# A change to a kernel

A Trainium2 kernel in Tile. Each change is traced through the code before it is run; then its result is given, and at the end why.

## The inputs

From the reference program:

~~~python
D_MODEL = 1024
BATCH = 1
SEQ = 256
DEPTH = 2
HEAD_DIM = 64
GROUP_WIDTH = D_MODEL // 2
GROUP_HEADS = GROUP_WIDTH // HEAD_DIM
RW_HEADS = GROUP_HEADS
RW_DIM = GROUP_WIDTH
DECAY_LORA = 64
AAA_LORA = 64
GATE_LORA = 128
RW_GN_EPS = 64e-5
MLA_HEADS = GROUP_HEADS
MLA_NOPE = HEAD_DIM
MLA_ROPE = HEAD_DIM // 2
MLA_V = HEAD_DIM
MLA_Q_RANK = D_MODEL // 4
MLA_KV_RANK = D_MODEL // 8
FOX_HEADS = GROUP_HEADS
FOX_DIM = GROUP_WIDTH
MOBA_HEADS = GROUP_HEADS
MOBA_DIM = GROUP_WIDTH
MOBA_BLOCK = 256
MOBA_TOPK = 3
MOBA_Q_CHUNK = 32
Q_BLOCK = 128
ROPE_THETA = 10000.0
NORM_EPS = 1e-6
D_FF = 256 * ((8 * D_MODEL // 3 + 255) // 256)
N_EXPERTS = 8
TOP_K = 2
D_EXPERT = 7 * D_MODEL // 2
RW_SIZES = (RW_DIM, RW_DIM, RW_DIM, DECAY_LORA, AAA_LORA, GATE_LORA)
RW_COLS = sum(RW_SIZES)
MLA_SIZES = (MLA_Q_RANK, MLA_KV_RANK, MLA_ROPE)
IN0_COLS = RW_COLS + sum(MLA_SIZES)
FOX_SIZES = (FOX_DIM, FOX_DIM, FOX_DIM, FOX_HEADS)
FOX_COLS = sum(FOX_SIZES)
def setup_inputs(seed: int = 0) -> dict:
    key = jax.random.key(seed)
    ks = iter(jax.random.split(key, 40))
    D = D_MODEL
    def nrm(shape, scale):
        return scale * jax.random.normal(next(ks), shape, jnp.float32)
    def gain(n):
        return 1.0 + nrm((n,), 0.05)
    return {
        'x': nrm((BATCH, SEQ, D), 1.0),
        'norm_mix_0': gain(D),
        'w_in_0': nrm((D, IN0_COLS), D ** -0.5),
        'shift_mu_0': jax.random.uniform(next(ks), (RW_COLS,), jnp.float32, 0.2, 0.8),
        'rw_w0_0': jax.random.uniform(next(ks), (RW_DIM,), jnp.float32, -6.0, -1.0),
        'rw_w2_0': nrm((DECAY_LORA, RW_DIM), DECAY_LORA ** -0.5),
        'rw_a0_0': nrm((RW_DIM,), 0.1),
        'rw_a2_0': nrm((AAA_LORA, RW_DIM), AAA_LORA ** -0.5),
        'rw_g2_0': nrm((GATE_LORA, RW_DIM), GATE_LORA ** -0.5),
        'rw_kk_0': 0.85 + nrm((RW_DIM,), 0.05),
        'rw_ka_0': 1.0 + nrm((RW_DIM,), 0.05),
        'rw_rk_0': nrm((RW_HEADS, HEAD_DIM), 0.1),
        'rw_lnx_g_0': gain(RW_DIM),
        'rw_lnx_b_0': nrm((RW_DIM,), 0.02),
        'mla_qnorm_0': gain(MLA_Q_RANK),
        'mla_wuq_0': nrm((MLA_Q_RANK, MLA_HEADS * (MLA_NOPE + MLA_ROPE)), MLA_Q_RANK ** -0.5),
        'mla_kvnorm_0': gain(MLA_KV_RANK),
        'mla_wukv_0': nrm((MLA_KV_RANK, MLA_HEADS * (MLA_NOPE + MLA_V)), MLA_KV_RANK ** -0.5),
        'w_out_0': nrm((MIX0_OUT, D), MIX0_OUT ** -0.5),
        'norm_ffn_0': gain(D),
        'ffn_wg_0': nrm((D, D_FF), D ** -0.5),
        'ffn_wu_0': nrm((D, D_FF), D ** -0.5),
        'ffn_wd_0': nrm((D_FF, D), D_FF ** -0.5),
        'norm_mix_1': gain(D),
        'w_in_1': nrm((D, IN1_COLS), D ** -0.5),
        'fox_bf_1': 3.0 + nrm((FOX_HEADS,), 0.5),
        'w_out_1': nrm((MIX1_OUT, D), MIX1_OUT ** -0.5),
        'norm_ffn_1': gain(D),
        'router_1': nrm((D, N_EXPERTS), D ** -0.5),
        'moe_wg_1': nrm((N_EXPERTS, D, D_EXPERT), D ** -0.5),
        'moe_wu_1': nrm((N_EXPERTS, D, D_EXPERT), D ** -0.5),
        'moe_wd_1': nrm((N_EXPERTS, D_EXPERT, D), D_EXPERT ** -0.5),
        'final_norm': gain(D),
    }
def setup_inputs(seed=0):
    import zlib
    import numpy as np
    out = dict(_drawn_inputs(seed))
    spreads = {}
    factors = {'rw_lnx_b_0': 4.024, 'mla_qnorm_0': 3.06}
    for name, (base, spread) in spreads.items():
        noise = np.random.default_rng([zlib.crc32(name.encode()), seed]).standard_normal(out[name].shape)
        drawn = base * np.exp(spread * noise) if base else spread * noise
        out[name] = __import__('jax').numpy.asarray(drawn.astype(out[name].dtype))
    for name, factor in factors.items():
        out[name] = (out[name] * factor).astype(out[name].dtype)
    return out
~~~

## The kernel

This version passes the check below. Parts that the changes do not touch are left out, as marked.

~~~python
import math
from contextlib import ExitStack, contextmanager
import numpy as np
import concourse.bass as bass
import concourse.tile as tile
from concourse import mybir
from concourse.bass import ds
F32 = mybir.dt.float32
# ... lines 9 to 14 stand in the diff
AX = mybir.AxisListType
PSUM = bass.MemoryType.PSUM
S = 256
D = 1024
NH = 8
DFF = 2816
NFB = DFF // 128
NE = 8
DE = 3584
NFC = DE // 512
CDEC = -math.exp(-0.5)
NEG = -1.0e30
NWRAW = 6
NRAW2 = 7
NRAW3 = 1
# ... lines 30 to 35 stand in the diff
    c = {}
    same = p[:, None] // 64 == p[None, :] // 64
    c["onesbd"] = same.astype(f)
    i, t = p[:, None] % 64, p[None, :] % 64
    strict, incl = same & (i < t), same & (i <= t)
    c["gmask_b"] = np.concatenate([-strict.astype(f), incl.astype(f)], 1)
    c["gmask_k"] = np.concatenate([strict, incl], 1).astype(f)
    i, t = p[:, None], p[None, :]
    msk = [((i // (2 << lv) == t // (2 << lv)) & (i >> lv < t >> lv))[:, p >> lv & 1 == 1].astype(f) for lv in range(6)]
    def rope(dim):
        inv = (f(10000.0) ** (-np.arange(0, dim, 2, dtype=f) / f(dim))).astype(f)
        ang = np.arange(S, dtype=f)[:, None] * inv[None, :]
        co, si = np.cos(ang), np.sin(ang)
        r = np.concatenate([co, co, -si, si], 1).reshape(2, 128, 2 * dim)
        return np.ascontiguousarray(r.transpose(1, 0, 2).reshape(128, 4 * dim)).astype(f)
    c["rope32"] = rope(32)
    e4 = np.zeros((128, 256), f)
    for b in range(2):
        for x in range(2):
            e4[2 * b + x, b * 128 + x * 64:b * 128 + (x + 1) * 64] = 1.0
    c["e4"] = e4
# ... lines 57 to 64 stand in the diff
    r, o = {}, 0
    for k, v in c.items():
        r[k] = (o, v.shape[1])
        o += v.shape[1]
    return r, o
_COFF, NCST = _offsets(_CST)
_LOFF, NCSL = _offsets(_CSL)
# ... lines 72 to 74 left out
for _k, _n in (("mu", 14), ("w0", 4), ("a0", 4), ("kk", 4), ("ka", 4), ("rk", 4), ("lg", 4), ("lb", 4), ("bf", 1), ("nf", 8)):
# ... lines 76 to 78 left out
def build(tc, I, out, dbg=None, upto=99):
    with ExitStack() as es:
        _build(tc, tc.nc, es, I, out, dbg or {}, upto)
def _build(tc, nc, es, I, out, dbg, upto):
    const = es.enter_context(tc.tile_pool(name="const", bufs=1))
    wraw = es.enter_context(tc.tile_pool(name="wraw", bufs=NWRAW))
    whl = es.enter_context(tc.tile_pool(name="whl", bufs=3))
    small = es.enter_context(tc.tile_pool(name="small", bufs=2))
    def left(stack, name, bufs):
        return stack.enter_context(tc.tile_pool(name=name, bufs=bufs, reuse_waits="tile"))
    def right(stack, name, bufs):
        return stack.enter_context(tc.tile_pool(name=name, bufs=bufs, side="right", reuse_waits="tile"))
    big = {}
    def set_big(stack, bufs):
        big[0] = left(stack, "big", bufs)
# ... lines 94 to 96 left out
    def set_banks(stack, **counts):
        banks.clear()
        for t, n in counts.items():
            banks[t] = stack.enter_context(tc.tile_pool(name="ps_" + t, bufs=n, space=PSUM, reuse_waits="tile"))
    def ps(shape, name, tag="ps"):
        return banks[tag].tile(shape, F32, name=name, tag=tag)
    @contextmanager
    def in_order(start=None):
        traced = nc.cur_bb.bb.instructions
        start = len(traced) if start is None else start
        yield
        prev = {}
        for i in traced[start:]:
            if i.engine in (mybir.EngineType.PE, mybir.EngineType.Activation, mybir.EngineType.DVE):
# ... lines 111 to 117 left out
    def load_pieces(src, n, piece, mid=None):
        raws = []
        for j in range(0, n, piece):
            raw = wraw.tile([128, 1024], F32, name="raw", tag="raw")
            w = min(piece, n - j)
            nc.sync.dma_start(raw[:, :w], src[:, j:j + w])
            raws.append(raw[:, :w])
            if len(raws) == 2 and mid is not None:
                mid()
        return raws
    def stream(src, n, piece=1024):
        raws = load_pieces(src, n, piece)
# ... lines 130 to 132 left out
    def split_raw(raw):
        w = raw.shape[-1]
        hi = whl.tile([128, 1024], F32R, name="whi", tag="whi")
        lo = whl.tile([128, 1024], F32R, name="wlo", tag="wlo")
        split_to(hi[:, :w], lo[:, :w], raw)
        return hi[:, :w], lo[:, :w]
    def split_to(hi, lo, src):
        nc.scalar.copy(out=hi, in_=src)
        nc.vector.tensor_tensor(out=lo, in0=src, in1=hi.bitcast(F32), op=OP.subtract)
    def mm3(o, a, b, start, stop):
        nc.tensor.matmul(o, lhsT=a[0], rhs=b[0], start=start, stop=False)
        nc.tensor.matmul(o, lhsT=a[1], rhs=b[0], start=False, stop=False)
        nc.tensor.matmul(o, lhsT=a[0], rhs=b[1], start=False, stop=stop)
    h = const.tile([128, 2, D], F32, name="h")
    xv = I["x"].rearrange("(t p) d -> p t d", p=128)
    nc.sync.dma_start(h[:, 0], xv[:, 0])
    ident = const.tile([128, 128], F32, name="ident")
    csk = const.tile([128, NCSK], F32, name="csk")
    before = ExitStack()
    es.enter_context(before)
    bconst = before.enter_context(tc.tile_pool(name="bconst", bufs=1))
    vec = bconst.tile([128, NVEC], F32, name="vec")
    csl = bconst.tile([128, NCSL], F32, name="csl")
    def gain(k, n=D, t=None, o=0, eng=None):
        g = t if t is not None else b4([128, D], "gain")
        src = I[k]
        (eng or nc.gpsimd).dma_start(g[:, o:o + n],
                                     bass.AP(tensor=src.tensor, offset=src.offset, ap=[[0, 128], [1, n]]))
        return g
    def C(k):
        for offs, t in ((_COFF, cst), (_LOFF, csl), (_KOFF, csk)):
            if k in offs:
                o, n = offs[k]
                return t[:, o:o + n]
# ... lines 167 to 169 left out
    pair_ = const.tile([128, 2], F32, name="eps")
    eps, dummy = pair_[:, 0:1], pair_[:, 1:2]
    nc.vector.memset(eps, 1e-6)
    def preload(func, after=None):
        after = eps if after is None else after.bitcast(F32)
        nc.scalar.activation(dummy, after, func, bias=eps, scale=0.0)
    preload(AF.Sqrt)
# ... lines 177 to 182 stand in the diff
        nc.sync.dma_start(csk, I["csk"])
        t = pool.tile([128, 6, 64], F32, name="T")
        nc.sync.dma_start(t, I["cmask"].rearrange("p (a b) -> p a b", b=64))
        nc.gpsimd.tensor_copy(cmask, t)
# ... lines 187 to 192 stand in the diff
            self.t = [(alloc([128, 4, S], name + "h", F32R), alloc([128, 4, S], name + "l", F32R))
                      for _ in range(-(-n // 4))]
        def __call__(self, k, s=slice(None)):
            hi, lo = self.t[k // 4]
            return hi[:, k % 4, s], lo[:, k % 4, s]
        def four(self, q, s=slice(None)):
            hi, lo = self.t[q]
            return hi[:, :, s], lo[:, :, s]
    def tok(tb):
        return slice(tb * 128, (tb + 1) * 128)
    half = (slice(0, 512), slice(512, 1024))
    def rsqrt(y, x, t):
        nc.vector.tensor_scalar(t.bitcast(I32), x.bitcast(I32), 1, None, op0=OP.logical_shift_right)
        nc.vector.tensor_scalar(y.bitcast(I32), t.bitcast(I32), -1.0, float(0x5F3759DF), op0=OP.mult, op1=OP.add)
        for _ in range(3):
            nc.vector.scalar_tensor_tensor(t, y, -0.5, y, op0=OP.mult, op1=OP.mult)
            nc.vector.tensor_tensor(out=t, in0=t, in1=x, op=OP.mult)
            nc.vector.scalar_tensor_tensor(y, t, 1.5, y, op0=OP.add, op1=OP.mult)
    def rstd(tb, junk, mid=None):
        ss = small.tile([128, 2], F32, name="ss", bufs=4)
        for q in range(2):
            o = junk[:, half[q % (junk.shape[-1] // 512)]]
            nc.scalar.activation(o, h[:, tb, half[q]], AF.Square, accum_out=ss[:, q:q + 1])
        if mid is not None:
            mid()
        nc.vector.tensor_scalar(ss[:, 0:1], ss[:, 0:1], 1.0 / D, 1e-6, op0=OP.mult, op1=OP.add)
        rs = small.tile([128, 1], F32, name="rs", bufs=4)
        nc.scalar.activation(rs, ss[:, 1:2], AF.Sqrt, bias=ss[:, 0:1], scale=1.0 / D)
        if mid is None:
            nc.vector.reciprocal(rs, rs)
        return rs
    class Norm:
# ... lines 225 to 229 left out
        def scale(self, tb, q):
            c = half[q]
            nc.vector.scalar_tensor_tensor(self.t[tb][:, c], h[:, tb, c], self.rs, self.g[:, c],
                                           op0=OP.mult, op1=OP.mult)
        def transpose(self, tb, q, tag="ps"):
            pt = ps([128, 4, 128], "pt", tag)
            for k in range(4):
                kb = 4 * q + k
                nc.tensor.transpose(pt[:, k, :], self.t[tb][:, kb * 128:(kb + 1) * 128], ident)
            return pt
        def block(self, tb, q, tag="ps"):
            hi, lo = self.u.four(q, tok(tb))
            split_to(hi, lo, self.transpose(tb, q, tag))
    class First:
        def __init__(self, src, n, help_, mid=None):
            self.n, self.w, self.help = n, {}, help_
            self.raws = load_pieces(src, 8 * n, 2 * n, mid)
        def split(self, i):
            raw, n = self.raws[i], self.n
            hi = whl.tile([128, 1024], F32R, name="whi", tag="whi")[:, :2 * n]
            lo = whl.tile([128, 1024], F32R, name="wlo", tag="wlo")[:, :2 * n]
            nc.scalar.copy(out=hi, in_=raw)
            for eng, c in ((nc.vector, slice(0, n)), (self.help, slice(n, 2 * n))):
                eng.tensor_tensor(out=lo[:, c], in0=raw[:, c], in1=hi[:, c].bitcast(F32), op=OP.subtract)
            self.w[i] = hi, lo
        def run(self, N, sink, tag="ps", at=2):
            acc = [ps([128, self.n], "tp", tag) for _ in range(2)]
            for j, (i, tb) in enumerate(((0, 0), (1, 0), (2, 0), (0, 1), (1, 1), (2, 1), (3, 0), (3, 1))):
                if j == at:
                    for q in range(2):
                        N.block(1, q)
                if i not in self.w:
                    self.split(i)
                tok_step(acc, N.u, self.w[i], self.n, i, tb)
                if i == 3:
                    sink(tb, acc[tb])
    def ring_gain(k):
        return gain(k, t=wraw.tile([128, D], F32, name="raw", tag="raw"))
# ... lines 268 to 309 left out
    def attention(att, qT, kT, vtok, scale, res, tags):
        tS, tP, tO = tags
        sums = att.tile([128, 2, NH], F32, name="sums")
        ri = att.tile([128, 2, NH], F32, name="ri")
        y = [b4([128, NH, 64], "yt") for _ in range(2)]
        for hh in range(NH):
# ... lines 316 to 336 left out
            pt = ps([128, 384], "PT", tP)
            for b in range(3):
                nc.tensor.transpose(pt[:, b * 128:(b + 1) * 128], P[:, b * 128:(b + 1) * 128], ident)
            PT = att.tile([128, 384], F32, name="PTs")
# ... lines 341 to 356 left out
        for tb in range(2):
            pt = ps([128, 4, 128], "pt", tP)
# ... lines 359 to 365 left out
    def down_proj(src, nk, y, func=None, tag="acc", hook=(), ahead=0):
        sp = stream(src, nk * 1024)
# ... lines 368 to 375 left out
        for k, tb in steps:
# ... lines 377 to 392 left out
    def tok_step(acc, u, w, n, i, tb):
        for k in range(2):
            kb = 2 * i + k
# ... lines 396 to 398 left out
    def tok_proj(src, n, u, sink, tag="ps"):
        sp = stream(src, 8 * n, piece=2 * n)
        acc = [ps([128, n], "tp", tag) for _ in range(2)]
        w = {}
        for i, tb in ((0, 0), (1, 0), (0, 1), (1, 1), (2, 0), (2, 1), (3, 0), (3, 1)):
# ... lines 404 to 412 left out
    def col_proj(src, nb, m, u, sink):
        sp = stream(src, nb * 8 * m, piece=8 * m)
        for j in range(nb):
            wh, wl = sp(j)
# ... lines 417 to 422 left out
    def run(*gens):
        gens = list(gens)
        while gens:
            for g in list(gens):
                if next(g, "end") == "end":
                    gens.remove(g)
# ... lines 429 to 440 left out
    def rope(alloc, dst, src, tab, d, tb, nh):
        co = tab[:, tb, None, 0:d].to_broadcast([128, nh, d])
        a, b = (alloc("rope", nh * d).rearrange("p (h d) -> p h d", d=d) for _ in range(2))
        hd = d // 2
# ... lines 445 to 450 left out
    with ExitStack() as l0:
        set_banks(l0, ps=4, pp0=2, pp1=2)
# ... lines 453 to 469 left out
        N = Norm(g0, [b4([128, D], "un") for _ in range(2)], b4)
# ... lines 471 to 517 left out
        def gates():
# ... lines 519 to 527 left out
        def decay(b):
            L = b1("L")
# ... lines 530 to 565 left out
        Y, bonus, mv = {}, {}, {}
# ... lines 567 to 572 left out
        def pair(p):
# ... lines 574 to 612 left out
            X = rt.tile([128, 4, 128], F32, name="X")
# ... lines 614 to 633 left out
                g = ps([128, 4, 128], "X", pp)
# ... lines 635 to 643 left out
            rk = b1("rk")
            nc.vector.scalar_tensor_tensor(rk, r, V("rk", p), k2[p], op0=OP.mult, op1=OP.mult)
# ... lines 646 to 678 left out
                y_ = ps([128, 64], "Y", pp)
# ... lines 680 to 736 left out
        def lat_T():
            for tb in range(2):
                pt = ps([128, 3, 128], "pt")
# ... lines 740 to 743 left out
        def mla():
# ... lines 745 to 748 left out
            def heads_T(w, src):
                for g in range(2):
                    t = qkT[w, g] = b4([128, 4, S], "qkT")
                    for hp in range(2):
                        pt = ps([96, 2, 2, 128], "qkT")
# ... lines 754 to 838 left out
        hook = []
# ... lines 840 to 843 left out
        end = [finish(2, True), finish(3, True)]
# ... lines 845 to 857 left out
        N = Norm(ring_gain("norm_ffn_0"), *norm_tiles(u0))
# ... lines 859 to 862 left out
    with ExitStack() as l0:
        set_banks(l0, ps=4, acc=4)
# ... lines 865 to 868 left out
        held = {}
        def gu_tok_sink(i):
            def sink(tb, acc):
# ... lines 872 to 877 left out
                pt = ps([128, 4, 128], "pt")
# ... lines 879 to 898 left out
        wraw0 = right(es, "wraw0", NRAW0)
# ... lines 900 to 906 left out
        N = Norm(ring_gain("norm_mix_1"), *norm_tiles(l1, [t[:, tb] for tb in range(2)]))
        w1s = I["w_in_1"]
        hook = []
# ... lines 910 to 920 left out
    with l1:
        mp = right(l1, "fox", 1)
        set_banks(psl1, ps=4, S=2, P=1, O=1)
# ... lines 924 to 966 left out
        def v_sink(i):
            def sink(tb, acc):
                nc.scalar.copy(out=vts[i][:, tb].rearrange("p h v -> p (h v)"), in_=acc)
# ... lines 970 to 974 left out
        tab = C("rope64").rearrange("p (t d) -> p t d", t=2)
        def qk_sink(w):
            def sink(tb, acc):
                rr = rr_.tile([128, NH, 64], F32, name="rr")
                rope(lambda n, w: rr_.tile([128, w], F32, name=n, bufs=3), rr,
                     acc.rearrange("p (h d) -> p h d", d=64), tab, 64, tb, NH)
                rf = rr.rearrange("p h d -> p (h d)")
                def turned():
                    pt = ps([128, 4, 128], "pt")
                    for k in range(4):
                        nc.tensor.transpose(pt[:, k, :], rf[:, k * 128:(k + 1) * 128], ident)
                    t = tok(tb)
                    if w:
                        nc.scalar.copy(out=kT[:, :, t], in_=pt)
                    else:
                        zz = qz[1].rearrange("p (j i) s -> p j i s", i=2)
                        nc.scalar.copy(out=zz[0:64, :, 0, t], in_=pt[0:64])
                        nc.scalar.copy(out=zz[64:128, :, 1, t], in_=pt[64:128])
                due.append(turned)
            return sink
        ring = [wraw0] * NRAW0
        def load(src, eng=None):
            p = ring.pop(0)
            ring.append(p)
            if p is wraw:
                return stream(src, 2048)
            raw = a8([128, 2048], "mraw") if p is a8p else p.tile([128, 2048], F32, name="mraw", tag="mraw")
            (eng or nc.sync).dma_start(raw, src)
            return lambda i: split_raw(raw[:, i * 1024:(i + 1) * 1024])
        early = []
        def load_early():
            early.append(load(I["moe"][0, 0, len(early)]))
        yc, yd = [], []
        with in_order(mark):
            first.run(N, v_sink(0))
        load_early()
        load_early()
        run(col_proj(w1s[:, 0:64], 1, 8, u, f_sink))
        run(col_proj(w1s[:, 64:4160], 4, 128, u, q_sink))
        load_early()
        run(col_proj(w1s[:, 4160:8256], 4, 128, u, k_sink))
# ... lines 1016 to 1020 left out
    wraw2 = right(es, "wraw2", NRAW2)
    hook = []
    out_ = down_proj(I["w_out_1"], 8, lambda k, *a: yd[0](k - 4, *a) if k > 3 else yc[0](k, *a), AF.Sqrt, "ps", hook)
# ... lines 1024 to 1027 left out
    t = unp.tile([128, 2, D], F32, name="un")
    N = Norm(ring_gain("norm_ffn_1"), [t[:, tb] for tb in range(2)])
    for kb in range(8):
        nc.gpsimd.tensor_scalar(rw[:, kb, :], rw[:, kb, :], V("nf", kb), None, op0=OP.mult)
    rtp = right(es, "route", 1)
    lg = {0: ps([128, 2, NE], "lg", "O")}
    tT = a8([128, 2, 8, 128], "tT")
    rt = rtp.tile([128, 2, 5, NE], F32, name="route")
# ... lines 1036 to 1045 stand in the diff
            nc.tensor.transpose(pt[:, k, :], h[:, tb, (4 * q + k) * 128:(4 * q + k + 1) * 128], ident)
        copy(out=tT[:, tb, 4 * q:4 * q + 4], in_=pt)
    def logits(tb, ks):
        for kb in ks:
            nc.tensor.matmul(lg[tb][:, 0, :], lhsT=tT[:, tb, kb, :], rhs=rw[:, kb, :], start=kb == 0, stop=kb == 7)
    def gained(tb):
        for c in half:
            nc.gpsimd.tensor_tensor(out=N.t[tb][:, c], in0=h[:, tb, c], in1=N.g[:, c], op=OP.mult)
    def scaled(tb):
        for c in half:
            nc.scalar.activation(N.t[tb][:, c], N.t[tb][:, c], AF.Copy, scale=scales[tb])
        if tb:
# ... lines 1058 to 1070 stand in the diff
        nc.vector.scalar_tensor_tensor(rank[:, tb], mb[:, tb], -1024.0, r, op0=OP.mult, op1=OP.add)
    def slots1():
        scales[1] = rstd(1, junk, lambda: scaled(0))
        def between():
            nc.vector.reciprocal(scales[1], scales[1])
            scaled(1)
        top2(1, between)
        psl1.close()
        set_banks(es, ps=3, gu=2, hT=1, Y=2)
        yield
        rkp = ps([128, 2, NE], "rank")
        nc.tensor.matmul(rkp[:, 0, :], lhsT=onesb, rhs=mb[:, 0], start=True, stop=False)
        nc.tensor.matmul(rkp[:, 0, :], lhsT=trib, rhs=mb[:, 1], start=False, stop=True)
        nc.tensor.matmul(rkp[:, 1, :], lhsT=onesb, rhs=mb[:, 0], start=True, stop=False)
# ... lines 1085 to 1091 stand in the diff
        for tb in range(2):
            nc.scalar.activation(comb[:, tb], comb[:, tb], AF.Exp, scale=scales[tb])
        yield
        preload(AF.Silu, comb[:, 0, 0:1])
        nc.vector.tensor_tensor(out=comb, in0=comb, in1=mb, op=OP.mult)
# ... lines 1097 to 1110 stand in the diff
                                 start=tb == 0 and (k == 0 or late is None), stop=tb == 1 and (k == 3 or late is None))
            pts = {}
            pick(0)
            if late is None:
# ... lines 1115 to 1160 stand in the diff
                if not raws:
                    load_unit()
                    if not units:
                        gf[0] = gain("final_norm", t=wraw.tile([128, D], F32, name="raw", tag="raw"), eng=nc.sync)
                sp, i = raws.pop(0)
                ready.append(sp(i))
# ... lines 1167 to 1191 stand in the diff
                nc.tensor.transpose(pt[:, f, :], sgt[:, f * 128:(f + 1) * 128], ident)
            hi = mt.tile([128, 4, 128], F32R, name="mhh")
            lo = mt.tile([128, 4, 128], F32R, name="mhl")
# ... lines 1195 to 1212 stand in the diff
            for q in range(2):
                c = half[q]
                split_to(yh[:, c], yl[:, c], Y[q])
                yield
# ... lines 1217 to 1230 stand in the diff
            for _ in range(NRAW2):
                load_unit()
            load_unit(nc.gpsimd)
# ... lines 1234 to 1272 stand in the diff
            mark = len(nc.cur_bb.bb.instructions)
        if step == "first":
            gained(0)
            scales[0] = rstd(0, junk)
            last = n
        if n == last + 1 and PRE:
            next(moe)
        if step is None and n == last + 2:
            for q in range(2):
                turn(0, q, nc.scalar.copy)
    gained(1)
    if PRE > 1:
        next(moe)
    def keep_warm(n):
        t = ps([128, 512], "warm", "ps")
        for _ in range(n):
            nc.tensor.matmul(t, lhsT=onesb, rhs=onesb[:, None, :].to_broadcast([128, 4, 128]), start=True, stop=True)
    logits(0, range(4))
    keep_warm(1)
    turn(1, 0, nc.scalar.copy)
    turn(1, 1, nc.vector.tensor_copy)
# ... lines 1294 to 1296 left out
    lg[1] = ps([128, 1, NE], "lg", "S")
# ... lines 1298 to 1303 left out
    mt = left(es, "moet", 2)
    mo = left(es, "moe", 1)
    wraw3 = left(es, "wraw3", NRAW3)
# ... lines 1307 to 1313 left out
    def final():
        ot = [wraw.tile([128, D], F32, name="raw", tag="raw") for _ in range(2)]
        for tb in range(2):
            r = small.tile([128, 1], F32, name="rf", bufs=4)
            nc.scalar.activation(ot[tb], h[:, tb], AF.Square, accum_out=r)
            nc.scalar.activation(r, r, AF.Sqrt, bias=eps, scale=1.0 / D)
            nc.vector.reciprocal(r, r)
            for q in range(2):
                c = half[q]
                nc.vector.scalar_tensor_tensor(ot[tb][:, c], h[:, tb, c], r, gf[0][:, c], op0=OP.mult, op1=OP.mult)
                nc.sync.dma_start(ov[:, tb, c], ot[tb][:, c])
    with in_order(mark):
# ... lines 1326 to 1334 stand in the diff
    return w.reshape(k // 128, 128, n // m, m).transpose(1, 2, 0, 3).reshape(128, -1)
def _rows(w):
    k, n = w.shape
    return w.reshape(k // 128, 128, n).transpose(1, 0, 2).reshape(128, -1)
def layout(a):
    a = {k: np.asarray(v) for k, v in a.items()}
    f = np.float32
    w = a["w_in_0"]
    rk = [w[:, i * 512:(i + 1) * 512] for i in range(3)]
    blk = [w[:, 1536:1664], w[:, 1664:1792]]
    for i, b in ((1, 0), (1, 1), (0, 0), (2, 0), (0, 1), (2, 1), (1, 2), (1, 3), (0, 2), (2, 2), (0, 3), (2, 3)):
        blk.append(rk[i][:, b * 128:(b + 1) * 128])
    w_in_0 = np.concatenate([_cols(np.concatenate(blk, 1)), _rows(w[:, 1792:2208])], 1)
    lora = np.zeros((128, 1536), f)
# ... lines 1349 to 1351 left out
    vec = np.zeros((128, NVEC), f)
    def put(k, v, n):
        o = _VOFF[k][0]
        vec[:, o:o + n] = v.reshape(n, 128).T
    put("mu", a["shift_mu_0"], 14)
    for k, n in (("w0", "rw_w0_0"), ("a0", "rw_a0_0"), ("kk", "rw_kk_0"), ("ka", "rw_ka_0"), ("rk", "rw_rk_0"),
                 ("lg", "rw_lnx_g_0"), ("lb", "rw_lnx_b_0")):
        put(k, a[n].reshape(-1), 4)
# ... lines 1360 to 1363 left out
    gu = np.stack([wg.reshape(D, NFB, 128)[:, 4:], wu.reshape(D, NFB, 128)[:, 4:]], 2).reshape(D, -1)
    w = a["w_in_1"]
    w_in_1 = np.concatenate([_cols(w[:, 1536:1544], 8), _cols(w[:, 0:512]), _cols(w[:, 512:1024]), _rows(w[:, 1024:1536])]
                            + [_rows(w[:, 1544 + i * 512:1544 + (i + 1) * 512]) for i in range(3)], 1)
    moe = np.empty((NE, NFC, 6, 128, 2048), f)
    for i, n in enumerate(("moe_wg_1", "moe_wu_1")):
        v = a[n].reshape(NE, 2, 4, 128, NFC, 512).transpose(0, 4, 1, 3, 2, 5)
        moe[:, :, 2 * i:2 * i + 2] = v.reshape(NE, NFC, 2, 128, 2048)
    v = a["moe_wd_1"].reshape(NE, NFC, 2, 2, 128, D).transpose(0, 1, 2, 4, 3, 5)
    moe[:, :, 4:6] = v.reshape(NE, NFC, 2, 128, 2048)
    r = dict(x=a["x"].reshape(S, D), vec=vec, w_in_0=w_in_0, lora=lora,
             mla_w=np.concatenate([_rows(a["mla_wuq_0"]), a["mla_wukv_0"]], 1),
             w_out_0=_rows(np.concatenate([a["w_out_0"][512:], a["w_out_0"][:512]])), ffn_gu=np.concatenate([_rows(wg[:, :512]), _rows(wu[:, :512]), _cols(gu)], 1), ffn_d=_rows(a["ffn_wd_0"]), w_in_1=w_in_1,
             w_out_1=_rows(a["w_out_1"]), router=a["router_1"], moe=moe, cst=np.concatenate(list(_CST.values()), 1),
             csl=np.concatenate(list(_CSL.values()), 1), csk=np.concatenate(list(_CSK.values()), 1),
             ident=np.eye(128, dtype=f), cmask=_MSK, norm_mix_0=a["norm_mix_0"], norm_ffn_0=a["norm_ffn_0"], norm_mix_1=a["norm_mix_1"],
             norm_ffn_1=a["norm_ffn_1"], final_norm=a["final_norm"], mla_qnorm=a["mla_qnorm_0"],
             mla_kvnorm=a["mla_kvnorm_0"])
    return {k: np.ascontiguousarray(v) for k, v in r.items()}
def kernel(**inputs):
    import concourse.bacc as bacc
    from concourse.bass_utils import run_bass_kernel_spmd
    arrays = layout(inputs)
    nc = bacc.Bacc("TRN2", target_bir_lowering=False, num_devices=1)
    I = {k: nc.dram_tensor(f"in_{k}", v.shape, mybir.dt.from_np(v.dtype), kind="ExternalInput").ap()
         for k, v in arrays.items()}
    out = nc.dram_tensor("out", (S, D), F32, kind="ExternalOutput").ap()
    with tile.TileContext(nc) as tc:
        build(tc, I, out)
    r = run_bass_kernel_spmd(nc, [{f"in_{k}": v for k, v in arrays.items()}], core_ids=[0])
    return r.results[0]["out"].reshape(1, S, D)
~~~

## The check

Each version is built for the chip and then run in the instruction-level simulator with its race detector on. The run must end, and the outputs must be finite and agree with the reference within bounds. A version can fail by a data race, a semaphore race, a deadlock, NaN or inf, wrong values, a read of memory that it has not written, or a refusal by the build. The simulator fills memory that was never written with NaN and refuses most reads of bytes that still belong to an earlier tile. Tile gives a tile its slot at its first write; tiles of one tag take their slots in the order in which the code first writes them, while other ready work may be reordered; a deadlock over slots is found when the kernel is built. The race detector takes semaphore waits and drains, with what follows from them, as order. Queue order serves between TensorE's matmuls and transposes, except in the row-tile case below; on another engine it does not order a compute instruction's write after an earlier compute instruction's read, whatever the distance. It also counts as data races, when nothing orders them, two engines on one PSUM bank and 32-partition quadrant, reads included; two matmuls from different row tiles of one tiling mode into one bank and quadrant; and two Pool instructions in which different Q7 cores both read or both write the same 16 partitions, the cores being counted from each operand's start partition. A wait on an engine's compute instruction covers its earlier compute instructions. Most reads of SBUF or PSUM bytes last written under another tensor's name are refused, padding included.

## Change 1, to the kernel above

~~~diff
--- before.py
+++ after.py
@@ -9,6 +9,7 @@
 F32R = mybir.dt.float32r
 BF = mybir.dt.bfloat16
 I32 = mybir.dt.int32
+I16 = mybir.dt.int16
 U8 = mybir.dt.uint8
 AF = mybir.ActivationFunctionType
 OP = mybir.AluOpType
@@ -30,6 +31,9 @@
 NRAW0 = 4
 AHEAD = 2
 PRE = 2
+PLACE = (0, 4, 1, 5, 2, 6, 3, 7)
+KIND = "LSLSLSLS"
+NLARGE = 4
 def _consts():
     p = np.arange(128)
     f = np.float32
@@ -57,8 +61,10 @@
     d = {"causal": np.where(p[None, :] <= p[:, None], 0.0, NEG).astype(f), "rope64": rope(64)}
     d["tri"] = (p[:, None] < p[None, :]).astype(f)
     e = np.arange(8)
-    k = {"iota": np.broadcast_to(np.arange(128, dtype=f) - 1024.0, (128, 128)).astype(f),
-         "tie": np.broadcast_to((e[None, :] < e[:, None]).astype(f).reshape(1, 64), (128, 64)).copy()}
+    d["iota"] = np.broadcast_to(np.arange(128, dtype=f) - 1024.0, (128, 128)).astype(f)
+    k = {"fold": np.concatenate([np.eye(64), np.eye(64)]).astype(f),
+         "place": np.broadcast_to(np.array(PLACE, f), (128, 8)).copy(),
+         "number": np.broadcast_to(e.astype(f), (128, 8)).copy()}
     return c, d, k, np.concatenate(msk, 1)
 _CST, _CSL, _CSK, _MSK = _consts()
 def _offsets(c):
@@ -177,6 +183,7 @@
     rw = const.tile([128, 8, NE], F32, name="router")
     nc.gpsimd.dma_start(rw, I["router"].rearrange("(k p) e -> p k e", p=128))
     trib, onesb = (const.tile([128, 128], BF, name=n) for n in ("trib", "onesb"))
+    iota = const.tile([128, 128], I16, name="iota")
     identb, causb = (bconst.tile([128, 128], BF, name=n) for n in ("identb", "causb"))
     def late_consts(pool):
         nc.sync.dma_start(csl, I["csl"])
@@ -187,6 +194,7 @@
         nc.gpsimd.tensor_copy(identb, ident)
         nc.gpsimd.tensor_copy(causb, C("causal"))
         nc.gpsimd.tensor_copy(trib, C("tri"))
+        nc.gpsimd.tensor_copy(iota, C("iota"))
         nc.gpsimd.memset(onesb, 1.0)
     class Blocks:
         def __init__(self, n, name, alloc):
@@ -1036,10 +1044,18 @@
     L, m, rank, comb, gm = (rt[:, :, i] for i in range(5))
     mb = rtp.tile([128, 2, NE], BF, name="mb")
     overi = rtp.tile([128, 1], I32, name="overi")
+    byt = rtp.tile([128, 3, NE], F32, name="byt")
+    cnt, place, room = (byt[:, i] for i in range(3))
+    rank_t, comb_t, first_, which = L, m, gm[:, 0], gm[:, 1]
+    idx = rtp.tile([128, NE], I32, name="idx")
     junk = ps([128, 512], "junk", "P")
     scales = {}
-    cmp_ = whl.tile([128, 1024], F32R, name="whi", tag="whi").bitcast(F32)[:, 0:2 * NE * NE].rearrange(
-        "p (w i j) -> p w i j", w=2, i=NE)
+    cmp3 = whl.tile([128, 1024], F32R, name="whi", tag="whi").bitcast(F32)[:, 0:3 * NE * NE].rearrange(
+        "p (w i j) -> p w i j", w=3, i=NE)
+    cmp_ = cmp3[:, 0:2]
+    def lower(t):
+        nj, ni = (C("number")[:, None, :], C("number")[:, :, None])
+        nc.vector.tensor_tensor(out=t, in0=nj.to_broadcast([128, NE, NE]), in1=ni.to_broadcast([128, NE, NE]), op=OP.is_lt)
     def turn(tb, q, copy):
         pt = ps([128, 4, 128], "pt", "S")
         for k in range(4):
@@ -1058,13 +1074,15 @@
             preload(AF.Silu, scales[tb])
     def top2(tb, between=None):
         l = L[:, tb]
+        if tb == 0:
+            lower(cmp3[:, 2])
         nc.vector.tensor_copy(l, lg[tb][:, 0, :])
         lj, li = l[:, None, :].to_broadcast([128, NE, NE]), l[:, :, None].to_broadcast([128, NE, NE])
         nc.vector.tensor_tensor(out=cmp_[:, 0], in0=lj, in1=li, op=OP.is_gt)
         nc.vector.tensor_tensor(out=cmp_[:, 1], in0=lj, in1=li, op=OP.is_equal)
         if between is not None:
             between()
-        nc.vector.tensor_tensor(out=cmp_[:, 1], in0=cmp_[:, 1], in1=C("tie").rearrange("p (i j) -> p i j", i=NE), op=OP.mult)
+        nc.vector.tensor_tensor(out=cmp_[:, 1], in0=cmp_[:, 1], in1=cmp3[:, 2], op=OP.mult)
         nc.vector.tensor_reduce(m[:, tb], cmp_.rearrange("p w i j -> p i w j"), axis=AX.XY, op=OP.add)
         nc.vector.tensor_scalar(mb[:, tb], m[:, tb], 1.5, None, op0=OP.is_lt)
     def slots(tb, r):
@@ -1085,7 +1103,7 @@
         nc.tensor.matmul(rkp[:, 1, :], lhsT=onesb, rhs=mb[:, 1], start=False, stop=True)
         slots(1, rkp[:, 0])
         yield
-        nc.vector.tensor_reduce(overi, rkp[:, 1, :], axis=AX.X, op=OP.max)
+        nc.vector.tensor_copy(cnt, rkp[:, 1, :])
     def gates():
         nc.vector.tensor_reduce(gm[:, :, 0], L, axis=AX.X, op=OP.max)
         nc.vector.tensor_tensor(out=comb, in0=L, in1=gm[:, :, 0:1].to_broadcast([128, 2, NE]), op=OP.subtract)
@@ -1097,14 +1115,76 @@
         nc.vector.tensor_reduce(gm[:, :, 1], comb, axis=AX.X, op=OP.add)
         nc.vector.reciprocal(gm[:, :, 1], gm[:, :, 1])
         nc.vector.tensor_tensor(out=comb, in0=comb, in1=gm[:, :, 1:2].to_broadcast([128, 2, NE]), op=OP.mult)
+        yield
+        yield from turns()
+    def sq8(ap):
+        return ap.rearrange("p (i j) -> p i j", i=NE)
+    def turns():
+        nc.vector.tensor_copy(first_, cnt)
+        nc.vector.tensor_scalar(first_[:, 0:1], cnt[:, 0:1], 1024.0, None, op0=OP.add)
+        t = mt.tile([128, 256], F32, name="sel", bufs=1)
+        cmp_ = t[:, 0:128].rearrange("p (w i j) -> p w i j", w=2, i=NE)
+        turn_of = sq8(t[:, 128:192])
+        lower(sq8(t[:, 192:256]))
+        cj, ci = first_[:, None, :].to_broadcast([128, NE, NE]), first_[:, :, None].to_broadcast([128, NE, NE])
+        nc.vector.tensor_tensor(out=cmp_[:, 0], in0=cj, in1=ci, op=OP.is_gt)
+        nc.vector.tensor_tensor(out=cmp_[:, 1], in0=cj, in1=ci, op=OP.is_equal)
+        yield
+        nc.vector.tensor_tensor(out=cmp_[:, 1], in0=cmp_[:, 1], in1=sq8(t[:, 192:256]), op=OP.mult)
+        nc.vector.tensor_reduce(place, cmp_.rearrange("p w i j -> p i w j"), axis=AX.XY, op=OP.add)
+        nc.vector.tensor_tensor(out=turn_of, in0=place[:, None, :].to_broadcast([128, NE, NE]),
+                                in1=C("place")[:, :, None].to_broadcast([128, NE, NE]), op=OP.is_equal)
+        yield
+        nc.vector.tensor_tensor(out=cmp_[:, 0], in0=turn_of, in1=C("number")[:, None, :].to_broadcast([128, NE, NE]), op=OP.mult)
+        nc.vector.tensor_reduce(which, cmp_[:, 0], axis=AX.X, op=OP.add)
+        nc.vector.tensor_copy(idx, which)
+        yield
+        for dst, src in ((rank_t, rank), (comb_t, comb)):
+            nc.vector.tensor_tensor(out=cmp_, in0=turn_of[:, None].to_broadcast([128, 2, NE, NE]),
+                                    in1=src[:, :, None, :].to_broadcast([128, 2, NE, NE]), op=OP.mult)
+            nc.vector.tensor_reduce(dst, cmp_, axis=AX.X, op=OP.add)
+            yield
+        nc.vector.tensor_scalar(room, place, NLARGE - 0.5, 64.0, op0=OP.is_lt, op1=OP.mult)
+        nc.vector.tensor_scalar(room, room, 64.0, None, op0=OP.add)
+        nc.vector.tensor_tensor(out=first_, in0=cnt, in1=room, op=OP.subtract)
+        nc.vector.tensor_reduce(overi, first_, axis=AX.X, op=OP.max)
+        for s in range(1, NE):
+            turn_reg[s] = nc.values_load(idx[0:1, s:s + 1], engines=[mybir.EngineType.SP], min_val=0, max_val=NE - 1,
+                                         skip_runtime_bounds_check_because="one-hot sum of 0 to 7")
+        yield
+    turn_reg = {}
     gf = [None]
-    def experts(es_list, late=None, hook=None):
+    def experts(kinds, late=None, hook=None):
         X, SEL = {}, {}
         side = [iter(())]
+        last = len(kinds) - 1
+        deferred = []
+        def after(n, f):
+            deferred.append([n, f])
+        def tick():
+            for d in list(deferred):
+                d[0] -= 1
+                if d[0] == 0:
+                    deferred.remove(d)
+                    d[1]()
+        def weights(e, fc, j):
+            if late is None or e == 0:
+                return I["moe"][e, fc, j]
+            return I["moe"][ds(turn_reg[e], 1), fc, j].rearrange("o p n -> (o p) n")
+        def col(e, w):
+            t = (rank, comb) if late is None or e == 0 else (rank_t, comb_t)
+            return lambda tb: t[w][:, tb, e:e + 1]
         def dispatch(e, late=None):
+            large = kinds[e] == "L"
             sel = mt.tile([128, 2, 128], F32, name="sel", bufs=1)
+            rk = col(e, 0)
             def pick(tb):
-                nc.vector.tensor_scalar(sel[:, tb, :], C("iota"), rank[:, tb, e:e + 1], None, op0=OP.is_equal)
+                if large:
+                    nc.vector.tensor_scalar(sel[:, tb, :], iota, rk(tb), None, op0=OP.is_equal)
+                else:
+                    nc.vector.tensor_scalar(sel[:, tb, :].rearrange("p (a b) -> p a b", a=2),
+                                            iota[:, None, 0:64].to_broadcast([128, 2, 64]), rk(tb), None,
+                                            op0=OP.is_equal)
             def gather(q, k, tb):
                 c = slice((4 * q + k) * 128, (4 * q + k + 1) * 128)
                 nc.tensor.matmul(pts[q][:, k, :], lhsT=N.t[tb][:, c], rhs=sel[:, tb, :],
@@ -1115,46 +1195,58 @@
                 pick(1)
             yield
             x = X[e] = mo.tile([128, 2, 8, 128], F32R, name="x")
-            if late is not None:
-                next(late)
+            if not large:
+                X[e] = x[:, 0]
+                pt = ps([128, 8, 64], "xT")
+                for kb in range(8):
+                    for tb in range(2):
+                        nc.tensor.matmul(pt[:, kb, :], lhsT=N.t[tb][:, kb * 128:(kb + 1) * 128], rhs=sel[:, tb, 0:64],
+                                         start=tb == 0, stop=tb == 1)
+                    if kb % 2:
+                        yield
+                split_to(x[:, 0, :, 0:64], x[:, 0, :, 64:128], pt)
+                yield
+            else:
+                if late is not None:
+                    next(late)
+                    for q in range(2):
+                        pts[q] = ps([128, 4, 128], "xT")
+                        for k in range(4):
+                            gather(q, k, 0)
+                            if (q, k) == (1, 1):
+                                next(late)
+                    pick(1)
+                    next(late, None)
                 for q in range(2):
-                    pts[q] = ps([128, 4, 128], "xT")
+                    if late is None:
+                        pts[q] = ps([128, 4, 128], "xT")
+                    pt = pts[q]
                     for k in range(4):
-                        gather(q, k, 0)
-                        if (q, k) == (1, 1):
-                            next(late)
-                pick(1)
-                next(late, None)
-            for q in range(2):
-                if late is None:
-                    pts[q] = ps([128, 4, 128], "xT")
-                pt = pts[q]
-                for k in range(4):
-                    if late is None:
-                        gather(q, k, 0)
-                    gather(q, k, 1)
-                    if k == 1:
-                        yield
-                split_to(x[:, 0, 4 * q:4 * q + 4], x[:, 1, 4 * q:4 * q + 4], pt)
-                yield
+                        if late is None:
+                            gather(q, k, 0)
+                        gather(q, k, 1)
+                        if k == 1:
+                            yield
+                    split_to(x[:, 0, 4 * q:4 * q + 4], x[:, 1, 4 * q:4 * q + 4], pt)
+                    yield
             pt = ps([128, 2, 128], "selT")
             for tb in range(2):
                 nc.tensor.transpose(pt[:, tb, :], sel[:, tb, :], ident)
             sT = SEL[e] = mt.tile([128, 2, 128], F32R, name="sT")
             nc.scalar.copy(out=sT, in_=pt)
             yield
-        units = [(es_list[0], 0, j) for j in range(4)]
-        for n, e in enumerate(es_list):
+        units = [(0, 0, j) for j in range(4)]
+        for e in range(len(kinds)):
             for fc in range(NFC):
                 if fc + 1 < NFC:
                     units += [(e, fc + 1, j) for j in range(4)]
-                elif n + 1 < len(es_list):
-                    units += [(es_list[n + 1], 0, j) for j in range(4)]
+                elif e < last:
+                    units += [(e + 1, 0, j) for j in range(4)]
                 units += [(e, fc, j) for j in (4, 5)]
         raws, ready = [(sp, i) for sp in early for i in range(2)], []
         del units[:len(early)], early[:]
         def load_unit(eng=None):
-            sp = load(I["moe"][units.pop(0)], eng)
+            sp = load(weights(*units.pop(0)), eng)
             raws.extend((sp, i) for i in range(2))
         def run_ahead(n=1 + AHEAD):
             while len(ready) < n and (raws or units):
@@ -1167,25 +1259,58 @@
         def piece():
             run_ahead()
             return ready.pop(0)
+        def mm2(o, a, b, start, stop):
+            nc.tensor.matmul(o, lhsT=a, rhs=b[0], start=start, stop=False)
+            nc.tensor.matmul(o, lhsT=a, rhs=b[1], start=False, stop=stop)
         def gate_up(e, fc):
+            large = kinds[e] == "L"
             acc = []
+            sums = {}
             for w in range(2):
                 a = ps([128, 512], "gu", "gu")
-                for hf in range(2):
-                    for i in range(2):
-                        wh, wl = piece()
-                        for k in range(2):
-                            kb = 4 * hf + 2 * i + k
-                            c = slice(k * 512, (k + 1) * 512)
+                for i in range(4):
+                    wh, wl = piece()
+                    for k in range(2):
+                        kb = 2 * i + k
+                        c = slice(k * 512, (k + 1) * 512)
+                        if large:
                             mm3(a, (X[e][:, 0, kb, :], X[e][:, 1, kb, :]), (wh[:, c], wl[:, c]), kb == 0, kb == 7)
-                        next(side[0], None)
+                        else:
+                            mm2(a, X[e][:, kb, :], (wh[:, c], wl[:, c]), kb == 0, kb == 7)
+                    tick()
+                    next(side[0], None)
                 acc.append(a)
+                if not large:
+                    t = sums[w] = mt.tile([128, 512], F32, name=("msg", "mhl")[w], **({} if w else {"bufs": 1}))
+                    after(1, lambda t=t, a=a: nc.scalar.copy(out=t, in_=a))
+            end = (e, fc) == (last, NFC - 1)
+            if not large:
+                return fold(sums, end)
             sgt = mt.tile([128, 512], F32, name="msg", bufs=1)
             nc.scalar.activation(sgt, acc[0], AF.Silu)
-            if (e, fc) == (es_list[-1], NFC - 1):
+            if end:
                 preload(AF.Sqrt)
             nc.vector.tensor_tensor(out=sgt, in0=sgt, in1=acc[1], op=OP.mult)
             return sgt
+        def fold(sums, end):
+            H = mt.tile([128, 4, 128], F32R, name="mhh")
+            t = mt.tile([128, 512], F32, name="mhl").rearrange("p (w f t) -> p w f t", w=2, f=4)
+            pt = []
+            def turned():
+                pt.append(ps([128, 2, 4, 64], "hT", "hT"))
+                for w in range(2):
+                    for f in range(4):
+                        nc.tensor.matmul(pt[0][:, w, f, :], lhsT=sums[w][:, f * 128:(f + 1) * 128], rhs=C("fold"),
+                                         start=True, stop=True)
+            def silu():
+                nc.scalar.activation(t[:, 0], pt[0][:, 0], AF.Silu)
+                if end:
+                    preload(AF.Sqrt)
+                nc.vector.tensor_tensor(out=t[:, 1], in0=t[:, 0], in1=pt[0][:, 1], op=OP.mult)
+            after(2, turned)
+            after(3, silu)
+            after(4, lambda: split_to(H[:, :, 0:64], H[:, :, 64:128], t[:, 1]))
+            return H
         def hidden_T(sgt):
             pt = ps([128, 4, 128], "hT", "hT")
             for f in range(4):
@@ -1195,18 +1320,22 @@
             split_to(hi, lo, pt)
             return hi, lo
         def down(e, fc, hd, Y, nx, every=0):
-            for hf in range(2):
-                for i in range(2):
-                    wh, wl = piece()
-                    f = 2 * hf + i
-                    if nx is not None and f == (3 if (e, fc) != (es_list[-1], NFC - 2) else 2):
-                        nx = hidden_T(nx)
-                    for q in range(2):
-                        c = half[q]
-                        mm3(Y[q], (hd[0][:, f, :], hd[1][:, f, :]), (wh[:, c], wl[:, c]),
-                            fc == 0 and f == 0, fc == NFC - 1 and f == 3)
-                        if every:
-                            next(side[0], None)
+            large = kinds[e] == "L"
+            turn = nx is not None and kinds[e if fc + 1 < NFC else e + 1] == "L"
+            for f in range(4):
+                wh, wl = piece()
+                if turn and f == (3 if (e, fc) != (last, NFC - 2) else 2):
+                    nx = hidden_T(nx)
+                for q in range(2):
+                    c = half[q]
+                    start, stop = fc == 0 and f == 0, fc == NFC - 1 and f == 3
+                    if large:
+                        mm3(Y[q], (hd[0][:, f, :], hd[1][:, f, :]), (wh[:, c], wl[:, c]), start, stop)
+                    else:
+                        mm2(Y[q], hd[:, f, :], (wh[:, c], wl[:, c]), start, stop)
+                    if every:
+                        next(side[0], None)
+                tick()
             return nx
         def combine(e, Y):
             yh, yl = mo.tile([128, D], F32R, name="yh"), mo.tile([128, D], F32R, name="yl")
@@ -1217,14 +1346,14 @@
                 if q == 0:
                     yield
             sT = SEL[e]
+            cb = col(e, 1)
             for tb in range(2):
                 for q in range(2):
                     c = half[q]
                     a = ps([128, 512], "cmb")
                     nc.tensor.matmul(a, lhsT=sT[:, tb, :], rhs=yh[:, c], start=True, stop=False)
                     nc.tensor.matmul(a, lhsT=sT[:, tb, :], rhs=yl[:, c], start=False, stop=True)
-                    nc.vector.scalar_tensor_tensor(h[:, tb, c], a, comb[:, tb, e:e + 1], h[:, tb, c],
-                                                   op0=OP.mult, op1=OP.add)
+                    nc.vector.scalar_tensor_tensor(h[:, tb, c], a, cb(tb), h[:, tb, c], op0=OP.mult, op1=OP.add)
                     for _ in range(3):
                         yield
         if late is not None:
@@ -1234,39 +1363,39 @@
             for n in range(PRE):
                 run_ahead(n + 1)
                 yield
-        run(dispatch(es_list[0], late))
+        run(dispatch(0, late))
         run_ahead()
-        hd = gate_up(es_list[0], 0)
+        hd = gate_up(0, 0)
         def turned():
             nonlocal hd
             yield
             hd = hidden_T(hd)
         side[0] = turned()
-        for n, e in enumerate(es_list):
+        for e in range(len(kinds)):
             Y = [ps([128, 512], "Y", "Y") for _ in range(2)]
             for fc in range(NFC):
                 if fc + 1 < NFC:
                     nx = gate_up(e, fc + 1)
-                elif n + 1 < len(es_list):
-                    nx = gate_up(es_list[n + 1], 0)
+                elif e < last:
+                    nx = gate_up(e + 1, 0)
                 else:
                     nx = None
-                swap = fc == NFC - 2 and n + 1 < len(es_list)
+                swap = fc == NFC - 2 and e < last
                 if swap:
                     side[0] = nxt
                 hd = down(e, fc, hd, Y, nx, swap)
                 if swap:
                     run(side[0])
-                if fc == 3 and n + 1 < len(es_list):
-                    nxt = dispatch(es_list[n + 1])
+                if fc == 3 and e < last:
+                    nxt = dispatch(e + 1)
                     next(nxt)
-                if (n, fc) == (0, 1) and hook is not None:
+                if (e, fc) == (0, 1) and hook is not None:
                     side[0] = hook()
             side[0] = combine(e, Y)
             next(side[0])
         run(side[0])
     ring[:0] = [wraw2] * NRAW2 + [a8p]
-    moe = experts(list(range(NE)), slots1(), gates)
+    moe = experts(KIND, slots1(), gates)
     last = 99
     for n, step in enumerate(out_):
         if step == "tail":
@@ -1326,9 +1455,14 @@
         run(moe)
         final()
     rv = nc.values_load(overi[0:1, 0:1])
+    with tc.If(rv > 0):
+        for tb in range(2):
+            nc.vector.tensor_tensor(out=rank[:, tb], in0=rank[:, tb], in1=room, op=OP.subtract)
+        run(experts("L" * NE))
+        final()
     with tc.If(rv > 128):
         nc.vector.tensor_scalar(rank, rank, -128.0, None, op0=OP.add)
-        run(experts(list(range(NE))))
+        run(experts("L" * NE))
         final()
 def _cols(w, m=128):
     k, n = w.shape
~~~

### Trace

1. Hunks in order.
 - `I16`, `PLACE`, `KIND`, `NLARGE`: constants.
 - `_consts`: `iota` moves to `csl` (+512 B per partition in `bconst`). `csk` goes from 192 to 80 columns: `fold` 64, `place` 8, `number` 8.
 - New int16 `iota` in `const`, written by Pool in `late_consts`.
 - `byt`, `idx`, aliases `rank_t, comb_t, first_, which`; `cmp_` widened to `cmp3` in a `whi` tile.
 - `top2` builds the tie mask; `slots1` copies the counts; `turns` appended to `gates`, with a `sel` tile and SP registers.
 - `experts`: small and large kinds, deferred work, dynamic weight address, `mm2`, `fold`.
 - Tail: a fallback at `rv > 0` before `rv > 128`.

2. Constants. `fold` is (128, 64), `place` and `number` (128, 8), so `concatenate(..., 1)` is legal. `C` finds `iota` in `csl`. The copy `nc.gpsimd.tensor_copy(iota, C("iota"))` follows the `csl` DMA, beside `trib`. Values -1024 to -897 fit int16. `csk` shrinks by 448 B while `iota` adds 256 B. The other pool totals cannot be formed.

3. Tie mask. `lower` gives j < i at [i, j], the old `tie`. `cmp3` uses 192 of 1024 columns. Does the `whi` slot get taken earlier against the weight splits? `lower` stands in `top2(0)` with only a copy between it and the old first write, and no other `whi` write falls between. The order holds.

4. Aliases. `rank_t` is `L`, `comb_t` is `m`. `L` is last read by the subtraction in `gates`, `m` by the `is_lt` in `top2`. Both precede `turns`. `first_` and `which` lie over `gm`, whose last reads are the reciprocal and the multiplication before `yield from turns()`. `cnt` is written at the third resume of `slots1`, by `next(late, None)`, long before the hook.

5. Ordering arithmetic. Expert 0 gets +1024, so place 0. `turn_of[t, e]` is place[e] == PLACE[t], so turn 0 is expert 0 and L turns take places 0 to 3. `room` is 64+64 for place < 3.5, else 64, agreeing with `KIND`. The operand [128, 2, 8, 8] has three free dims. Products are 0 or 1 times integers near 1024, or times gates, hence exact. One-hot sums give `idx` in 0..7.

6. The `sel` slot, bufs=1: does the scratch tile meet a live `sel`? Expert 0's `sel` is last read by the `selT` transposes in `dispatch(0)`. The hook starts after fc=1; `gate_up(0, 3)` gives 8 resumes: exp, normalise, compare, turn_of, idx, rank, comb, registers. The scratch is last read at resume 7. `dispatch(1)` first writes its `sel` at the end of fc=3. No overlap, and the ninth resume ends the generator in `gate_up(0, 4)`.

7. Registers before use. Unit (1, 0, 0) has index 4+6*6 = 40. The preloads are 4 early, 7, and one on Pool: 12 units, all expert 0. At resume 8, 20 units are consumed and the printed loads are made on empty `raws`, so index 40 comes far later. The DMA with a register address is on `nc.sync`, and the registers are loaded for SP. Could SP's wait for `idx` block weights that `turns` needs? DVE work before `turns` uses pieces whose loads are traced before the register loads, so no cycle. Hidden ring changes do not alter who issues a load made without `eng`: both paths in `load` then use `nc.sync`.

8. Small gather. `sel` gets both 64-column halves from `iota[:, None, 0:64]`. `pt` [128, 8, 64] is exactly 2 KiB, one bank. Each kb group closes before the next `start`; a PSUM page of the Trainium skill says a new start clears bits, not data, so finished columns stand. `split_to` fills all of `x[:, 0]`. `x[:, 1]` is unwritten; `mm2` reads only `X[e][:, kb, :]`.

9. Arithmetic of the halves. Gate rows 0-63 hold hi times W, rows 64-127 lo times W. `sums` times `fold` adds row t and t+64, giving [ffn, 64] in fp32. `pt` [128, 2, 4, 64] is 512 fp32. `H` again has hi and lo halves, Y holds two partial rows, and `sT` has the selection in both halves, so `cmb` sums them.

10. Deferred counts. The copy of w=0 runs in w=1's i=0 tick. After w=1, `down` gives four ticks: copy, folding matmuls, silu and product, split into `H`. `H` is complete at the end of f=3, and the next `down` is its first reader. The last trip, turn 7 fc=6, is folded during `down(7, 5)`. Expert 0 is L, so the initial `turned` hidden transpose has a plain `sgt`.

11. Slots of `mhl` (2) at L to S. During `down(L, 6)` the live `lo` holds one, `sums[1]` the other from tick 1. The silu tile at tick 3 is the third: deadlock? `sums[1]` is last read by the tick 2 matmuls, so its slot is free. Even if the other slot were taken, it is released by the f=3 matmuls, whose weight splits were traced ahead (three pieces ready) and need no silu. No cycle. `mhh` holds `hi` and `H`: two. From S to L, `hidden_T` takes a free `mhh` beside `H`. `msg`: `sgt` of (L, 6) is read by the transpose in `down(L, 5)`, before `sums[0]`.

12. PSUM. `gu` has two banks: a0 is copied in w=1, a1 at tick 1 of `down`, before the next `gate_up`. `hT` has one bank, its silu and product finished before the next fold. ACT reads `pt[0][:, 0]` and DVE reads `pt[0][:, 1]`, but DVE also needs `t[:, 0]`, which orders the two reads. The product has one PSUM input, the limit the Trainium skill's PSUM page gives.

13. L and S switching in `down`: `turn` looks at the kind of the next chunk, so `H` is never passed to `hidden_T`. `combine(7)` uses `rank_t/comb_t` by turn, and `col` keeps `rank/comb` for e=0. `x` (bufs=1) is rewritten in the swap after `gate_up(e, 6)` has read it.

14. Fallback. Place 4 may exceed 64 tokens. Then `rv > 0` subtracts `room` per expert from `rank`, so leftovers begin at -1024; served tokens fall below -1024, unselected ones stay at -128 or more. No false match. At most 192 remain in a small expert, which `rv > 128` covers. With `late` None, weights are static and columns by expert. `final()` rewrites the output from the updated `h`.

15. Sign of `overi`. It may be negative when all fit. If the comparison took it as unsigned, the extra passes would select nothing and add zero. Whether `values_load` objects to a negative value is not printed.

16. Weighing. No fault is established. The riskiest access is the dynamic `I["moe"][ds(turn_reg[e], 1), fc, j]`, closed by `turn_reg[s] = nc.values_load(idx[0:1, s:s + 1], engines=[mybir.EngineType.SP]...` at resume 8, before unit 40. Remaining risk lies in builder limits and unseen pool totals. The forecast is that the version passes.

Verdict before the run: it passes the check (chance of passing: 77 in 100).

### Result

The version passed the check. It also gave the right result on a Trainium2 chip.

## Why change 1 passed

A near version deadlocked:

~~~text
DeadlockException: Deadlock detected!
Tile mraw_6427 (needed by I-6428, InstDMACopy from kernel.py::1010) is waiting for a slot of tag 'mraw' (without tag= or offset=, a tile's tag is its name) of pool 'wraw0' (bufs=4); all of that tag's slots are held by mraw_4675, mraw_4677, mraw_4869, mraw_5003.
Tile whi_5842 (needed by I-5844, InstTensorCopy from kernel.py::146) is waiting for a slot of tag 'whi' (without tag= or offset=, a tile's tag is its name) of pool 'whl' (bufs=3); all of that tag's slots are held by whi_5803, whi_5821, whi_5832.
[cut]
~~~

From that version to this one:

~~~diff
--- before.py
+++ after.py
@@ -1057,5 +1057,4 @@
         nj, ni = (C("number")[:, None, :], C("number")[:, :, None])
         nc.vector.tensor_tensor(out=t, in0=nj.to_broadcast([128, NE, NE]), in1=ni.to_broadcast([128, NE, NE]), op=OP.is_lt)
-    lower(cmp3[:, 2])
     def turn(tb, q, copy):
         pt = ps([128, 4, 128], "pt", "S")
@@ -1076,4 +1075,6 @@
     def top2(tb, between=None):
         l = L[:, tb]
+        if tb == 0:
+            lower(cmp3[:, 2])
         nc.vector.tensor_copy(l, lg[tb][:, 0, :])
         lj, li = l[:, None, :].to_broadcast([128, NE, NE]), l[:, :, None].to_broadcast([128, NE, NE])
~~~

`cmp3` lives in tag `whi` of pool `whl`, which has three slots. The same tag serves every weight split in `w_out_1`'s projection and every expert piece. By the Tile rule stated with the check, a tile takes its slot at its first write, and tiles of one tag are first written in code order.

Here that first write is `lower(cmp3[:, 2])` inside `top2`, under `if tb == 0`. Only the copy of the logits separates it from the old first write. The slot is therefore taken where the kernel before the change took it.

The near version called `lower` right after its definition, before the loop `for n, step in enumerate(out_)` ran. `cmp3` then held a slot until the last read in `top2(1)`, which needs the finished `h`. The projection and the pieces preloaded by `next(moe)` had two slots left.

The message fits. `whi_5842`, needed by I-5844, waits with all three `whi` slots held, and `mraw_6427` waits behind four held slots of `wraw0`. One of the `whi` holders is likely `cmp3`; the message does not say which. The two versions differ only in where that call stands. The rule comes from the check's text and the slot counts from code and message.

The trace in hindsight. The forecast was right. Step 3 decided it: "no other `whi` write falls between" is exactly the property the near version broke, though the step did not spell out the deadlock that an earlier write would bring. Recounted: unit (1, 0, 0) at index 40, 12 preloaded units, 20 consumed, eight resumes, four ticks in `down`, `csk` 192 to 80 columns. Step 7 rested partly on left-out ring lines, and step 2 left pool totals open; the pass settles that the build found room and no cycle. Step 15 stays open, since no run shows the sign of `overi`. Whether the `rv > 0` pass of step 14 was taken is also not shown.

To carry over. When a change adds an early write to a tile that shares a tag with streamed weights, check where its first write now falls in code order. Count the slots left for the stream until that tile's last read.
